# A change to a kernel

A Trainium2 kernel in raw Bass. Each change is traced through the code before it is run; then its result is given, and at the end why.

## The inputs

From the reference program:

~~~python
D_MODEL = 1024
BATCH = 1
SEQ = 512
DEPTH = 1
N_META = 16
EPS = 1e-6
D_FF = 2816
MLA_HEADS = 8
MLA_Q_RANK = 256
MLA_KV_RANK = 128
MLA_NOPE = 64
MLA_ROPE = 32
MLA_V = 64
ROPE_THETA = 10000.0
Q_BLOCK = 128
GDN_HEADS = 8
GDN_DK = 64
GDN_DV = 64
CONV_K = 4
CHUNK = 64
SPLITS = (MLA_Q_RANK, MLA_KV_RANK, MLA_ROPE,
          GDN_HEADS * GDN_DK, GDN_HEADS * GDN_DK, GDN_HEADS * GDN_DV,
          GDN_HEADS, GDN_HEADS, GDN_HEADS * GDN_DV,
          D_MODEL, D_MODEL)
D_IN = sum(SPLITS)
GDN_CONV_CH = 2 * GDN_HEADS * GDN_DK + GDN_HEADS * GDN_DV
HEAD_DIM = 64
D_MIX = D_MODEL
A_HEADS = D_MIX // 2 // HEAD_DIM
A_KV = A_HEADS // 4
B_HEADS = D_MIX // 2 // HEAD_DIM
B_KV = B_HEADS // 4
D_A = A_HEADS * HEAD_DIM
D_B = B_HEADS * HEAD_DIM
KV_A = A_KV * HEAD_DIM
KV_B = B_KV * HEAD_DIM
N_HEADS_TOTAL = A_HEADS + B_HEADS
SWA_WINDOW = 128
ATTN_BLOCK = 128
CMP_LEN = 32
CMP_STRIDE = 16
CMP_HIDDEN = 256
SEL_LEN = 64
SEL_TOPK = 16
NSA_WINDOW = 512
NSA_Q_CHUNK = 32
def setup_inputs(seed=0):
    out = dict(first_inputs(seed))
    for name, value in second_inputs(seed + 1).items():
        if name != "x":
            out[name + "_2"] = value
    return out
def setup_inputs(seed=0):
    import zlib
    import numpy as np
    out = dict(_drawn_inputs(seed))
    spreads = {}
    factors = {'ffn1_norm': 5.821,
     'mix_norm': 4.563,
     'q_norm': 8.0,
     'kv_norm': 8.0,
     'gdn_norm': 7.908,
     'ffn2_norm': 7.483,
     'final_norm': 2.902,
     'b_ada_2': 8.0,
     'norm_gain_2': 5.818,
     'b_nsa_gate_2': 8.0,
     'q_gain_a_2': 8.0,
     'k_gain_a_2': 8.0,
     'sinks_2': 49.783,
     'q_gain_b_2': 8.0,
     'k_gain_cmp_2': 8.0,
     'k_gain_sel_2': 8.0,
     'k_gain_win_2': 8.0,
     'cmp_pos_k_2': 8.0,
     'cmp_pos_v_2': 3.282,
     'w_cmp_k1_2': 5.766,
     'w_cmp_k2_2': 5.322,
     'rel_bias_2': 4.322}
    for name, (base, spread) in spreads.items():
        noise = np.random.default_rng([zlib.crc32(name.encode()), seed]).standard_normal(out[name].shape)
        drawn = base * np.exp(spread * noise) if base else spread * noise
        out[name] = __import__('jax').numpy.asarray(drawn.astype(out[name].dtype))
    for name, factor in factors.items():
        out[name] = (out[name] * factor).astype(out[name].dtype)
    return out
~~~

## The kernel

This version passes the check below. Parts that the changes do not touch are left out, as marked.

~~~python
import math
from contextlib import ExitStack
import numpy as np
import concourse.bass as bass
from concourse import mybir
P = 128
D_MODEL, SEQ, N_META, D_FF = 1024, 512, 16, 2816
EPS = 1e-6
KD = D_MODEL // P
T1 = N_META + SEQ
HT = T1 // 2
NH = 8
FJ = D_FF // P
FH = FJ // 2
QT = SEQ // P
CH = 64
NCH = (T1 + 48) // CH
PAD = NCH * CH - T1
NU = 4 * NCH
# ... lines 20 to 22 left out
LEVELS = 6
NCMP = 31
NEG = -1.0e30
SLOT = 2048
# ... lines 27 to 33 left out
START = {}
_n = 0
for _name, _c, _ in STREAM:
    START[_name] = _n
# ... lines 38 to 46 left out
    COLS[_name] = _n
    _n += _c
NCOLS = _n
TABS = {}
# ... lines 51 to 57 stand in the diff
NTAB = _n
GROUPS = 4 + 3 * QT
def build(nc, io):
    f32, f32r = mybir.dt.float32, mybir.dt.float32r
    ALU, ACT, AX = mybir.AluOpType, mybir.ActivationFunctionType, mybir.AxisListType
    ctx = ExitStack()
    def sem(name):
        return ctx.enter_context(nc.semaphore(name))
# ... lines 66 to 81 left out
    WHI = place("WHI", [P, 2, SLOT], f32r)
    WLO_AT = top[0] + 4 * SLOT
    WLO = place("WLO", [P, 2, SLOT], f32r)
# ... lines 85 to 87 left out
    CST = place("CST", [P, 8])
# ... lines 89 to 96 left out
    def region(start, *items):
        off, out = start, []
        for name, shape, dtype in items:
            out.append(at(name, shape, dtype, off))
            off += size(shape)
            assert off <= 229344, (name, off)
        return out + [off]
# ... lines 104 to 107 left out
    RSTD, SQ, _ = region(a_u, ("RSTD", [P, T1], f32), ("SQ", [P, KD, T1], f32))
    _, _, GH, GL, TANH, SILU, GF, ADA, SILUC, JUNK, SILUT, _ = region(
# ... lines 110 to 113 left out
    GHS, GLS, _ = region(a_u + size([P, T1]) + size([P, 48]), ("GHS", [P, FH, SEQ], f32r), ("GLS", [P, FH, SEQ], f32r))
    REV = TAB[0:16, TABS["oh"]:TABS["oh"] + 383]
    NROW = NCH * CH
    PR, CT, CTT, CHI, CLO, CF, a_w1 = region(
        a_u, ("PR", [P, 4, T1], f32), ("CT", [P, 2, T1], f32), ("CTT", [P, 2, T1], f32),
        ("CHI", [P, 3, T1], f32r), ("CLO", [P, 3, T1], f32r), ("CF", [P, 3, T1], f32))
    RQ, RK, _ = region(a_u + 8 * size([P, T1]) + size([P, 3, T1]), ("RQ", [P, T1], f32), ("RK", [P, T1], f32))
    ROT, a_rot = region(a_u + 4 * size([P, T1]), ("ROT", [P, 4, SEQ], f32))
# ... lines 122 to 132 stand in the diff
    OTH, OTL, a_tr = region(a_ot, ("OTH", [P, 4, SEQ], f32r), ("OTL", [P, 4, SEQ], f32r))
    GSQ, _ = region(a_tr - size([P, 8, T1]), ("GSQ", [P, 8, T1], f32))
    TR, a_prc = region(a_tr, ("TR", [40, 4, NROW], f32))
    EU, _ = region(a_tr, ("EU", U3, f32))
    PRC, GPB, _ = region(a_prc, ("PRC", [P, 12, NROW], f32), ("GPB", [P, NU], f32))
    CT1 = TAB[:, TABS["cos"]:TABS["cos"] + 2 * T1].rearrange("p (a b) -> p a b", a=2)
    GB, IT, VB, SV, SE, a_se = region(
        arena, ("GB", U3, f32), ("IT", U3, f32), ("VB", U3, f32), ("SV", [P, 2, 4, CH], f32),
        ("SE", [P, 4, CH], f32))
    assert a_se <= a_qk
    IX, QX, a_qx = region(WHI_AT + 4 * SLOT, ("IX", U3, f32), ("QX", U3, f32))
    assert a_qx <= WLO_AT + 4 * SEQ
    VTANH, _ = region(arena + 2 * size(U3), ("VTANH", [P, 4, T1], f32))
# ... lines 146 to 149 left out
    VN, _ = region(a_qk + 3 * size(U3), ("VN", [P, 2, 4, CH], f32))
    UL2, UH2, _ = region(a_prc + 12 * size([P, NROW]) - 2 * size([P, KD, SEQ]), ("UL2", [P, KD, SEQ], f32r),
                         ("UH2", [P, KD, SEQ], f32r))
    GOH, GOL, OSQ, OR, ZT, _ = region(
# ... lines 154 to 161 left out
    W1K, _ = region(a_v + 13 * size([P, SEQ]), ("W1K", [P, 16, 256], f32))
    W1V, _ = region(a_oc - size([P, QT, SEQ]) - size([P, 16, 256]), ("W1V", [P, 16, 256], f32))
    XP, _ = region(a_oc - size([P, QT, SEQ]), ("XP", [P, 2, 16, 64], f32))
    HTN, HCT, _ = region(a_oc, ("HTN", [P, 256], f32), ("HCT", [P, 256], f32))
    CPT, _ = region(a_oc, ("CPT", [NCMP, 2, NH, P], f32))
# ... lines 167 to 170 left out
    KSQ, KRS, _ = region(a_psq, ("KSQ", [P, 32], f32), ("KRS", [P, 32], f32))
    PSQ, PRS = (TAB[:, TABS[x]:TABS[x] + 2 * SEQ].rearrange("p (a b) -> p a b", a=2) for x in ("cos", "lvl"))
    CPB, _ = region(a_v, ("CPB", [P, 4 * NH, NCMP], f32))
    YH, YL, _ = region(arena, ("YH", [P, KD, SEQ], f32r), ("YL", [P, KD, SEQ], f32r))
    PB2, PTS2, NM2, RS2, RI2, NMF, _ = region(
        a_oc, ("PB2", [P, 2, 2, SEQ], f32), ("PTS2", [P, 2, 2, SEQ], f32), ("NM2", [P, 12 * NH], f32),
        ("RS2", [P, 12 * NH], f32), ("RI2", [P, 12 * NH], f32), ("NMF", [P, 2, 16], f32))
    OB, YF, _ = region(a_v, ("OB", [P, SEQ], f32), ("YF", [P, SEQ], f32))
    DSB = KEEP[:, 0:SEQ]
    PS = ctx.enter_context(nc.psum_tensor("PS", [P, 8, 512], f32))
    def tab(name, a=0, b=None):
        b = b if b is not None else P
        return TAB[:, TABS[name] + a:TABS[name] + b]
    def col(name, k=0, n=1):
        return COL[:, COLS[name] + k:COLS[name] + k + n]
    IDENT, ONES, BONES = tab("ident"), tab("ones"), tab("bones")
    EPS_AP = CST[:, 0:1]
# ... lines 188 to 210 left out
    def halves(ap):
        return ap.rearrange("p (a b) -> p a b", a=2)
# ... lines 213 to 216 left out
    hi_rdy, lo_rdy = sem("weights_hi_ready"), sem("weights_lo_ready")
    mm_done, evac = sem("chunk_multiplied"), sem("chunk_evacuated")
# ... lines 219 to 230 left out
    uq_ps, q_act, kn_ps, k_act, kr_rdy, rot_rdy, kr_in = (sem(x) for x in (
        "q_tile_in_psum", "q_nope_copied", "k_tile_in_psum", "k_nope_copied", "k_rope_ready", "q_rope_read", "k_rope_products"))
    s_ps, max_rdy, exp_rdy = sem("scores_in_psum"), sem("max_ready"), sem("exp_ready")
    pt_ps, pt_rdy, pv_done = sem("probs_t_in_psum"), sem("probs_t_ready"), sem("values_done")
# ... lines 235 to 237 left out
    l_sq, l_ss, l_r = sem("qk_conv_squared"), sem("qk_conv_summed"), sem("qk_conv_logs")
# ... lines 239 to 260 left out
    kc_ps, kc_f, kc_sq, kc_ss, kc_r, kc_rdy = (sem(x) for x in (
        "cmp_kv_psum", "cmp_kv_copied", "cmp_k_squared", "cmp_k_summed", "cmp_k_rstd", "cmp_k_ready"))
    cs_ps, cs_z, cs_e, cs_p, ct_ps, ct_ev, co_ps, co_rdy = (sem(x) for x in (
        "cmp_scores", "cmp_shifted", "cmp_exp", "cmp_probs", "cmp_probs_t", "cmp_probs_t_ready",
# ... lines 265 to 272 stand in the diff
        "far_min_ready"))
    U0, I0, G0 = 4 * NH, 4 * QT, QT
    class Chain:
        def __init__(self, eng, s):
# ... lines 277 to 288 left out
        after = chunk_width(ORDER[at_ + 1], 0) if at_ + 1 < len(ORDER) else 0
# ... lines 290 to 330 left out
    def spans(c0, w):
        return [(c0, w)] if w <= 512 else [(c0, w // 2), (c0 + w // 2, w // 2)]
    def pieces(w):
        return [(0, w, 0)] if w <= 512 else [(0, HT, 512 - HT), (HT, HT, 0)]
    def head_pairs():
        out = []
        for qi in range(QT):
            for b, kind in enumerate(("A", "sel", "win")):
# ... lines 339 to 341 left out
                    out.append(dict(qi=qi, b=b, kind=kind, j=j, first=first, w=w, near=min(w, 2 * P),
                                    group=3 * qi + b, last=j == 3))
        return out
    PAIRS = head_pairs()
# ... lines 346 to 351 stand in the diff
            return PS[:, 2 * p:2 * p + 2, :].rearrange("p a b -> p (a b)")[:, a:b]
        return PS[:, 2 * (i % 2) + p, a:b]
    block = ctx.enter_context(nc.Block())
    @block.sync
    def _(sp):
# ... lines 357 to 362 left out
        def load(name):
            def body(n, j, turn, slot, nxt):
                if isinstance(n, int) and n == 0:
                    return
                if not isinstance(n, int) or n >= 2:
                    sp.wait_ge(lo_rdy, n)
# ... lines 369 to 376 left out
        def spread_rows():
            sp.wait_ge(gt_d, 6)
            sp.dma_start(io["rows"][0], RW[B8, 0, :]).then_inc(row_st, 16)
            sp.dma_start(io["rows"][1], RW[A8, 1, :]).then_inc(row_st, 16)
            sp.wait_ge(row_st, 32)
            for i, (t, landed) in enumerate(((EU, kx_ld), (QX, qx_ld))):
                if i:
                    sp.wait_ge(kn_ps, 4)
# ... lines 385 to 397 left out
        for j in range(4):
            sp.wait_ge(evac, n0 + j + 1)
            sp.dma_start(io["out"][2 * j:2 * j + 2].rearrange("k p t -> p k t"),
                         H[:, 2 * j:2 * j + 2, N_META:T1]).then_inc(out_st, 16)
        sp.wait_ge(out_st, 64)
    @block.gpsimd
    def _(pool):
# ... lines 405 to 413 left out
        pool.wait_ge(mm_done, START["uq"])
# ... lines 415 to 441 left out
    def _(pe):
        mm = nc.tensor.matmul
        def mm3(out, slot, c, hi, lo, first, last, w=P):
            mm(out, WHI[:, slot, c:c + w], hi, start=first, stop=False)
            mm(out, WLO[:, slot, c:c + w], hi, start=False, stop=False)
            return mm(out, WHI[:, slot, c:c + w], lo, start=False, stop=last)
# ... lines 448 to 468 left out
        def ffn(f, c0, w):
            hi, lo = parts(3 * f)
            gh, gl = hidden(f)
            for half in range(2):
                def up(n, j, turn, slot, nxt):
# ... lines 474 to 479 left out
                    for k in range(KD):
                        if isinstance(n, int) and n == 0:
                            pe.wait_ge(lo_rdy, 1 + k // (KD // 2))
# ... lines 483 to 490 left out
                    last.then_inc(mm_done, 1)
                def down(n, j, turn, slot, nxt):
                    pe.wait_ge(lo_rdy, n + 2)
# ... lines 494 to 499 left out
                    last.then_inc(mm_done, 1)
# ... lines 501 to 516 left out
        def project(v, inside=None):
            c0, w = NORMS[v]
            hi, lo = parts(v)
            def body(n, j, turn, slot, nxt):
                pe.wait_ge(lo_rdy, n + 2)
# ... lines 522 to 524 left out
                for k in range(KD):
# ... lines 526 to 532 left out
                    for t in range(2):
                        for b, (a, m, c) in enumerate(pieces(w)):
                            last = mm3(PS[:, 4 * slot + (2 if w > 512 else 1) * t + b, c:c + m], slot,
                                       (t * KD + k) * P, hi[:, k, a:a + m], lo[:, k, a:a + m],
                                       k == 0, k == KD - 1)
                last.then_inc(mm_done, 1)
# ... lines 539 to 541 left out
            if j in (3, 5):
                pe.wait_ge(c_r, j // 2)
            into(n, j, turn, slot, nxt)
        stream(pe, "w1", with_latents, straight=True)
# ... lines 546 to 592 stand in the diff
                   IDENT[:, 32:P].rearrange("p (i c) -> p i c", i=3)[:, :, 0:NH], start=True, stop=True)
            for t in range(4):
                last = mm(PS[:, 6, P + NCH * t:P + NCH * (t + 1)],
                          TAB[R8, TABS["sel"] + t * P:TABS["sel"] + (t + 1) * P],
# ... lines 597 to 611 left out
                    last = mm(bank(2), cvu(1, u, p), i64, start=True, stop=True)
            last.then_inc(pr_ps, 1)
        def latent_attention():
            n = len(LATENT)
# ... lines 616 to 624 stand in the diff
                    for p in range(2):
                        h = x["j"] + 4 * p
                        if 0 < i < WIDE:
                            pe.wait_ge(exp_rdy, 2 * (i - 1) + p + 1)
                        q = QH[0:96, h, P * x["qi"]:P * (x["qi"] + 1)]
# ... lines 630 to 654 stand in the diff
                    x, s = LATENT[i - 3], (i - 3) % 2
                    pe.wait_ge(pt_rdy, i - 2)
                    pe.wait_ge(pc_rdy1, i - 2)
                    if i == 3:
# ... lines 659 to 674 stand in the diff
                    pe.wait_ge(ri_rdy, g + 1)
                    pe.wait_ge(pt_rdy, i - 1)
                    for j in range(4):
                        for p in range(2):
                            f = RI1[:, NH * g + 2 * j + p:NH * g + 2 * j + p + 1].to_broadcast([P, CH])
                            last = mm(PS[CH * p:CH * (p + 1), 7, P * j:P * (j + 1)], f, IDENT, start=True, stop=True)
                    last.then_inc(den_ps, 1)
        def pair_attention():
            n = len(PAIRS)
            for i in range(n + 3):
                if i < n:
                    x, s = PAIRS[i], i % 2
                    if i >= 2:
                        pe.wait_ge(exp_rdy, U0 + 2 * (i - 1))
# ... lines 689 to 698 left out
                    last.then_inc(s_ps, 1)
                if 0 <= i - 2 < n:
                    x, s = PAIRS[i - 2], i % 2
                    for p in range(2):
                        pe.wait_ge(exp_rdy, U0 + 2 * (i - 2) + p + 1)
                        if i >= 3:
                            pe.wait_ge((pt_rdy, pc_rdy1)[p], I0 + i - 2)
# ... lines 706 to 708 left out
                        last.then_inc(pt_ps, 1)
                if 0 <= i - 2 < n and PAIRS[i - 2]["last"]:
                    g = PAIRS[i - 2]["group"]
                    pe.wait_ge(ri_rdy, G0 + g + 1)
                    if g:
                        pe.wait_ge(den_rdy, G0 + g)
# ... lines 715 to 719 left out
                if 0 <= i - 3 < n:
                    x, s = PAIRS[i - 3], (i - 3) % 2
                    pe.wait_ge(pt_rdy, I0 + i - 2)
                    pe.wait_ge(pc_rdy1, I0 + i - 2)
# ... lines 724 to 726 left out
                    for t in range(tiles_):
                        for p in range(2):
                            rows = slice(CH * p, CH * (p + 1))
                            v = VT[:, x["first"] + t, P * x["b"] + CH * p:P * x["b"] + CH * (p + 1)]
                            last = mm(PS[rows, 6, P * x["j"]:P * (x["j"] + 1)], v,
# ... lines 732 to 738 stand in the diff
        pe.wait_ge(pt_rdy, len(LATENT))
        pe.wait_ge(pc_rdy1, len(LATENT))
        pe.wait_ge(o_free, QT)
        for b in range(1, NB):
# ... lines 743 to 757 left out
        for g in range(NB // SIDE):
            for lv in range(LEVELS):
# ... lines 760 to 774 left out
                for x in range(SIDE if lv else 0):
                    b = SIDE * g + x
                    pe.wait_ge(ab_rdy, SIDE * ((LEVELS - 1) * g + lv - 1) + x + 1)
# ... lines 778 to 789 left out
            for x in range(SIDE):
                b = SIDE * g + x
                pe.wait_ge(t_rdy, SIDE * (LEVELS * (g + 1) - 1) + x + 1)
# ... lines 793 to 804 left out
        for n in range(NCH):
# ... lines 806 to 808 left out
            for t in range(4):
                for p in range(2):
                    rows, u, _ = tiles(t, p, 0)
# ... lines 812 to 815 left out
            if n < NCH - 1:
                for t in range(4):
                    for p in range(2):
                        rows, u, _ = tiles(t, p, 0)
# ... lines 820 to 824 left out
            for t in range(4):
                for p in range(2):
                    rows, u, _ = tiles(t, p, 0)
# ... lines 828 to 1003 left out
    def _(act):
        A = nc.scalar.activation
        chain = Chain(act, act_chain)
# ... lines 1007 to 1014 left out
        def rstd(out, sums, d, scale=1.0, eps=0):
# ... lines 1016 to 1019 left out
        def row_factors(v):
            c0, w = NORMS[v]
            act.wait_ge(ss_done, TURN[v])
            if v == 0:
                r = RSTD[:, :].rearrange("p (b e n) -> p e b n", b=2, e=2)
                for e in range(2):
                    last = A(r[:, e, :, :], PS[:, e:4:2, e * HT:e * HT + T1 // 4], ACT.Ln, bias=CST[:, 0:1],
                             scale=1.0 / D_MODEL)
# ... lines 1028 to 1068 left out
        A(first_half(WHI, 0), first_half(RAW, 0), ACT.Copy).then_inc(hi_rdy, 1)
# ... lines 1070 to 1072 left out
        A(first_half(WHI, 1), first_half(RAW, 1), ACT.Copy).then_inc(hi_rdy, 1)
# ... lines 1074 to 1080 left out
        A(SILUT[:, :], SILUC[:, :], ACT.Tanh, scale=0.5).then_inc(ct_rdy, 1)
        ready_for_rstd()
        ffn(0, 0, T1)
        def conv_tanh(c):
            for t in (2 * c - 4, 2 * c - 3):
# ... lines 1086 to 1088 left out
                A(CTT[:, t % 2, :], CT[:, t % 2, :], ACT.Tanh, scale=0.5).then_inc(cv_t, 1)
        def conv_squares(c):
            t = 2 * c - 4
            act.wait_ge(cv_s, t + 2)
            A(GSQ[:, t:t + 2, :], PRC[:, t:t + 2, PAD:], ACT.Square).then_inc(l_sq, 2)
        def latents(j):
# ... lines 1095 to 1098 left out
            if j == 4:
                act.wait_ge(gt_d, 1)
                A(TR[R8, 2:4, :], TR[R8, 2:4, :], ACT.Exp).then_inc(gt_a, 1)
                A(CST[R8, 2:3], COL[R8, COLS["alog"]:COLS["alog"] + 1], ACT.Exp).then_inc(gt_a, 1)
                act.wait_ge(gt_a, 2)
                A(TR[R8, 2:4, :], TR[R8, 2:4, :], ACT.Ln, bias=1.0).then_inc(gt_a, 1)
# ... lines 1105 to 1108 left out
            if j == 5:
                act.wait_ge(c_f, 1)
                A(CHI[:, :, :], CF[:, :, :], ACT.Copy).then_inc(c_hi, 1)
# ... lines 1112 to 1120 left out
        stream(act, "w1", with_conv, straight=True)
        n = START["uq"]
        hi_part(n + 1, 1, (n + 1) // 2, WIDTH["ukv"])
        act.wait_ge(kr_in, 3)
# ... lines 1125 to 1147 stand in the diff
                if 0 <= i - 2 < n:
                    w, s = LATENT[i - 2]["w"], i % 2
# ... lines 1150 to 1159 stand in the diff
                        c = 2 * i + p
                        act.wait_ge(max_rdy, c + 1)
                        A(PB1[:, s, p, 0:x["n"]], scores(i, p, 0, x["n"]), ACT.Exp, bias=NM1[:, c:c + 1],
                          scale=-1.0, accum_out=RS1[:, c:c + 1]).then_inc(exp_rdy, 1)
                if 0 <= i - 2 < n and LATENT[i - 2]["last"]:
                    g = LATENT[i - 2]["g"]
# ... lines 1166 to 1168 left out
                    A(DSB1[:, :], PS[:, 7, :], ACT.Copy).then_inc(den_rdy, 1)
# ... lines 1170 to 1174 left out
                if i == 13:
                    act.wait_ge(px_d, 2)
                    A(EU[:, :, :], EU[:, :, :], ACT.Exp).then_inc(eu_a, 1)
                if i == n + 1:
                    act.wait_ge(px_d, 5)
                    for b in range(NB):
                        A(units(IT, b), units(IX, b), ACT.Exp).then_inc(it_a, 1)
                if 0 <= i - 4 < n and LATENT[i - 4]["last"]:
                    qi = LATENT[i - 4]["qi"]
                    act.wait_ge(ot_f, LATENT[i - 4]["g"] + 1)
                    A(OTH[:, 0:4, P * qi:P * (qi + 1)], OTF1[:, :].rearrange("p (f q) -> p f q", f=4),
                      ACT.Copy).then_inc(ot_hi, 1)
        def pair_attention():
            n = len(PAIRS)
            ys = 0
            for i in range(n + 5):
                if 0 <= i - 2 < n:
                    w = PAIRS[i - 2]["w"]
                    act.wait_ge(pt_ps, U0 + 2 * (i - 2) + 1)
                    if i >= 4:
                        act.wait_ge(pv_done, I0 + i - 3)
                    A(PTS2[:, i % 2, 0, 0:w], PS[:, 4, 0:w], ACT.Copy).then_inc(pt_rdy, 1)
                if 0 <= i - 2 < n and PAIRS[i - 2]["last"]:
# ... lines 1198 to 1201 left out
                    A(DSB, PS[:, 7, :], ACT.Copy).then_inc(den_rdy, 1)
                if i < n:
                    x, s = PAIRS[i], i % 2
                    for p in range(2):
                        c = NH * x["group"] + 2 * x["j"] + p
                        act.wait_ge(max_rdy, U0 + 2 * i + p + 1)
                        if i >= 2:
                            act.wait_ge(pt_ps, U0 + 2 * (i - 2) + p + 1)
                        A(PB2[:, s, p, 0:x["w"]], PS[:, 2 - 2 * s + p, 0:x["w"]], ACT.Exp, bias=NM2[:, c:c + 1],
                          scale=-1.0, accum_out=RS2[:, c:c + 1]).then_inc(exp_rdy, 1)
# ... lines 1212 to 1214 left out
                if 0 <= i - 4 < n and PAIRS[i - 4]["last"] and PAIRS[i - 4]["kind"] != "sel":
# ... lines 1216 to 1219 left out
                    A(YH[:, f:f + 4, P * x["qi"]:P * (x["qi"] + 1)],
                      YF[:, :].rearrange("p (f q) -> p f q", f=4), ACT.Copy).then_inc(ot_hi, 1)
# ... lines 1222 to 1379 left out
    def _(dve):
        V = nc.vector
        chain = Chain(dve, dve_chain)
        TT, STT, TS = V.tensor_tensor, V.scalar_tensor_tensor, V.tensor_scalar
# ... lines 1384 to 1392 left out
        def low(v, k):
            c0, w = NORMS[v]
            dve.wait_ge(uh_rdy, KD * ROUND[v] + k + 1)
            hi, lo = parts(v)
# ... lines 1397 to 1590 left out
        def gate_columns():
# ... lines 1592 to 1600 left out
            TS(GPA[:, 1, :], GPA[:, 1, :], -1.0, -math.log(2.0), ALU.mult, ALU.add).then_inc(gt_d, 1)
            TT(GPA[:, 4, :], GPA[:, 3, :], GPA[:, 0, :], ALU.subtract).then_inc(gt_d, 1)
        def with_conv(n, j, turn, slot, nxt):
# ... lines 1604 to 1621 left out
            if j == 5:
                dve.wait_ge(c_hi, 1)
                TT(CLO[:, :, :], CF[:, :, :], CHI[:, :, :].bitcast(f32), ALU.subtract).then_inc(c_lo, 1)
# ... lines 1625 to 1641 left out
        dve.wait_ge(evac, START["uq"])
        n = START["uq"]
        scale = -float(96) ** -0.5
        cos, sin = tab("cos", 0, T1), tab("sin", 0, T1)
        dve.wait_ge(cv_s, 8)
        dve.wait_ge(uq_ps, 4)
        for r in range(2):
            STT(ROT[:, r, :], PS[:, r, 0:SEQ], scale, cos[:, N_META:T1], ALU.mult, ALU.mult)
            last = STT(ROT[:, 2 + r, :], PS[:, 2 + r, 0:SEQ], scale, sin[:, N_META:T1], ALU.mult, ALU.mult)
        last.then_inc(rot_rdy, 1)
        dve.wait_ge(rot_rdy, 1)
        for h in range(NH):
# ... lines 1654 to 1691 stand in the diff
                    dve.wait_ge(pt_ps, 2 * (i - 2) + 2)
                    if i >= 4:
                        dve.wait_ge(pv_done, i - 3)
                    V.tensor_copy(PTS1[:, i % 2, 1, 0:w], PS[:, 5, 0:w]).then_inc(pc_rdy1, 1)
                value_taps(i)
                if 0 <= i - 5 < n and LATENT[i - 5]["last"]:
                    qi = LATENT[i - 5]["qi"]
                    sl = slice(P * qi, P * (qi + 1))
                    dve.wait_ge(ot_hi, LATENT[i - 5]["g"] + 1)
                    TT(OTL[:, 0:4, sl], OTF1[:, :].rearrange("p (f q) -> p f q", f=4),
                       OTH[:, 0:4, sl].bitcast(f32), ALU.subtract).then_inc(ot_lo, 1)
                if 0 <= i - 3 < n and LATENT[i - 3]["last"]:
                    g = LATENT[i - 3]["g"]
                    dve.wait_ge(pv_done, i - 2)
                    dve.wait_ge(den_rdy, g + 1)
                    TT(OTF1[:, :], PS[:, 6, :], DSB1[:, :], ALU.mult).then_inc(o_free, 1)
                    dve.wait_ge(o_free, g + 1)
                    dve.sem_inc(ot_f, 1)
        def pair_attention():
            n = len(PAIRS)
            fars = ys = 0
            def tiles4(ap):
                return ap.rearrange("p (f q) -> p f q", f=4)
            for i in range(n + 6):
# ... lines 1716 to 1727 stand in the diff
                        z = PS[:, 2 - 2 * s + p, w - near:w]
                        first = NSINK[:, h:h + 1] if x["kind"] == "A" else NMF[:, p, fars - 1:fars] if w > near else 3.0e38
                        bias = DT[:, (h if x["kind"] == "A" else 8 + h), 2 * P - near:2 * P]
                        V.tensor_tensor_reduce(z, z, bias, 1.0, first, ALU.add, ALU.min, NM2[:, c:c + 1])\
# ... lines 1732 to 1742 left out
                if 0 <= i - 1 < n and PAIRS[i - 1]["last"]:
# ... lines 1744 to 1746 left out
                    dve.wait_ge(exp_rdy, U0 + 2 * i)
# ... lines 1748 to 1756 left out
                if 0 <= i - 2 < n:
                    w = PAIRS[i - 2]["w"]
                    dve.wait_ge(pt_ps, U0 + 2 * (i - 2) + 2)
                    if i >= 4:
                        dve.wait_ge(pv_done, I0 + i - 3)
                    V.tensor_copy(PTS2[:, i % 2, 1, 0:w], PS[:, 5, 0:w]).then_inc(pc_rdy1, 1)
# ... lines 1763 to 1769 left out
                if 0 <= i - 3 < n and PAIRS[i - 3]["last"]:
                    x = PAIRS[i - 3]
                    g, qi = x["group"], x["qi"]
                    dve.wait_ge(pv_done, I0 + i - 2)
                    dve.wait_ge(den_rdy, G0 + g + 1)
# ... lines 1775 to 2076 left out
        dve.sem_inc(evac, 1)
        next_lo(n + 1, (n + 1) % 2, WIDTH["wi"])
        dve.wait_ge(mm_done, n + 2)
# ... lines 2080 to 2087 left out
        dve.wait_ge(mm_done, n + 1)
# ... lines 2089 to 2091 left out
        def last_product(n, j, turn, slot, nxt):
            next_lo(n, slot, nxt)
            dve.wait_ge(mm_done, n + 1)
# ... lines 2095 to 2105 left out
def tables():
    t = np.zeros((P, NTAB), np.float32)
    def put(name, a):
        t[:a.shape[0], TABS[name]:TABS[name] + a.shape[1]] = a
# ... lines 2110 to 2121 left out
    put("mB", np.where(dist >= 0, 0, -NEG))
    n = np.arange(NCMP)
    ok = np.stack([(16 * n[None] + 31) <= (P * q + p[:, None]) for q in range(QT)], 1).reshape(P, -1)
    put("cneg", np.where(ok, 0, NEG))
    put("c01", ok.astype(np.float32))
    s, c = (p % CH)[:, None], np.arange(CH)[None]
    put("i64", (s == c).astype(np.float32))
    put("mlater", np.where(c >= s, 0, NEG))
    hs = np.zeros((P, 4, NH), np.float32)
# ... lines 2131 to 2136 stand in the diff
    for h in range(NH):
        sel[h, P * (h // 2) + CH * (h % 2):P * (h // 2) + CH * (h % 2 + 1)] = 1
    sel[32:40] = sel[64:72] = sel[0:8]
    put("sel", sel)
    d = 255 - np.arange(383)
    nn = np.maximum(d, 0)
    nf = np.maximum(nn, 1).astype(np.float32)
    large = 16 + (np.log(nf / np.float32(16)) / np.float32(np.log(8.0)) * np.float32(16)).astype(np.int32)
# ... lines 2145 to 2155 left out
def lay_out(x):
# ... lines 2157 to 2179 left out
    uq = x["w_uq"][0].reshape(256, NH, 96)
    rope = uq[:, :, 64:96]
    swap = np.concatenate([rope[:, :, 16:32], rope[:, :, 0:16]], axis=2)
    a["uq"] = tiled(np.concatenate([uq[:, :, 0:64].reshape(256, 512), rope.reshape(256, 256),
                                    swap.reshape(256, 256)], axis=1)).transpose(1, 0, 2).reshape(1, P, SLOT)
    ukv = x["w_ukv"][0].reshape(P, NH, 128)
# ... lines 2186 to 2205 left out
    def put(name, v):
        c[:, COLS[name]:COLS[name] + v.shape[1]] = v
# ... lines 2208 to 2211 left out
    for name, key in (("gdn", "gdn_norm"), ("qa", "q_gain_a_2"), ("qb", "q_gain_b_2"), ("ka", "k_gain_a_2"),
                      ("ks", "k_gain_sel_2"), ("kw", "k_gain_win_2"), ("kc", "k_gain_cmp_2")):
        put(name, np.tile(x[key][0], 2)[:, None])
# ... lines 2215 to 2222 left out
def program(nc, shapes):
# ... lines 2224 to 2226 left out
    io["rows"] = nc.dram_tensor("rows", [2, NH, NCH * CH], mybir.dt.float32).ap()
# ... lines 2228 to 2239 left out
~~~

## The check

Each version is built for the chip and then run in the instruction-level simulator with its race detector on. The run must end, and the outputs must be finite and agree with the reference within bounds. A version can fail by a data race, a semaphore race, a deadlock, NaN or inf, wrong values, a read of memory that it has not written, or a refusal by the build. The simulator fills memory that was never written with NaN and refuses most reads of bytes that still belong to an earlier tile.

## Change 1, to the kernel above

~~~diff
--- before.py
+++ after.py
@@ -51,7 +51,7 @@
 _n = 0
 for _name, _c in [("ident", 128), ("ones", 128), ("bones", 128), ("cos", T1), ("sin", T1),
                   ("mA", 256), ("mB", 256), ("cneg", 4 * NCMP), ("c01", 4 * NCMP), ("i64", CH),
-                  ("mlater", CH), ("hs", 4 * NH), ("lvl", LEVELS * CH), ("sel", 4 * 128),
+                  ("mlater", CH), ("hs", 4 * NH), ("hm", NH), ("lvl", LEVELS * CH), ("sel", 4 * 128),
                   ("oh", 383)]:
     TABS[_name] = _n
     _n += _c
@@ -122,11 +122,12 @@
     KROT = PR
     QH, KH, a_qk = region(arena, ("QH", [96, NH, SEQ], f32), ("KH", [96, NH, T1], f32))
     assert a_qk <= a_u
-    VM, PB1, PTS1, PTM, DSB1, OTF1, NM1, RS1, RI1, NMF1, a_at1 = region(
+    VM, PB1, PTS1, PTM, PM, ZERO, DSB1, OTF1, NM1, RS1, RI1, NMF1, a_at1 = region(
         a_qk, ("VM", [P, 5, SEQ], f32), ("PB1", [P, 2, 2, T1], f32), ("PTS1", [P, 2, 2, SEQ], f32),
-        ("PTM", [N_META, 2, 2, P], f32), ("DSB1", [P, SEQ], f32), ("OTF1", [P, SEQ], f32),
+        ("PTM", [P, P], f32), ("PM", [P, 2, NH, N_META], f32), ("ZERO", [P, P], f32r), ("DSB1", [P, SEQ], f32), ("OTF1", [P, SEQ], f32),
         ("NM1", [P, 4 * NH], f32), ("RS1", [P, 4 * NH], f32), ("RI1", [P, 4 * NH], f32),
         ("NMF1", [P, 4 * NH], f32))
+    CHM, _ = region(a_qk, ("CHM", [P, 2, P], f32r))
     RW, GPA, a_rw = region(a_at1, ("RW", [P, 3, NROW], f32), ("GPA", [P, 5, NU], f32))
     a_ot = arena + 74752
     assert a_rw <= a_ot and a_w1 <= a_ot and a_rot <= a_at1
@@ -265,8 +266,8 @@
         "cmp_o_psum", "cmp_o_ready"))
     out_st, cs_n = sem("out_stored"), sem("cmp_probs_scaled")
     sink_s, se_rdy = sem("sink_shifted"), sem("state_decayed")
-    vm_rdy, fm_rdy, row_st, kx_ld, qx_ld, px_d = (sem(x) for x in (
-        "value_tile_copied", "latent_far_min_ready", "gate_rows_stored", "k_rows_spread",
+    kv_rdy, row_st, kx_ld, qx_ld, px_d = (sem(x) for x in (
+        "key_or_value_copied", "gate_rows_stored", "k_rows_spread",
         "q_rows_spread", "exponents_shifted"))
     pc_rdy1, ri_rdy, den_ps, den_rdy, ob_rdy, far_rdy = (sem(x) for x in (
         "pair_probs_copied_1", "factors_ready", "factors_t_psum", "factors_t_ready", "branch_sum_ready",
@@ -346,6 +347,8 @@
     LATENT = [dict(g=g, qi=QT - 1 - g, j=j, w=P * (QT - g), n=N_META + P * (QT - g), last=j == 3)
               for g in range(QT) for j in range(4)]
     WIDE = sum(x["n"] > SEQ for x in LATENT)
+    def scored(i, p):
+        return 2 * i + p + 1 if i < WIDE else WIDE + i + 1
     def scores(i, p, a, b):
         x = LATENT[i]
         if x["n"] > SEQ:
@@ -546,47 +549,52 @@
         pe.wait_ge(evac, START["uq"] - 1)
         pe.wait_ge(lo_rdy, START["uq"] + 2)
         pe.wait_ge(c_lo, 1)
-        for t in (4, 5, 6, 7, 2, 3, 0, 1):
-            if t == 2:
-                pe.wait_ge(evac, START["uq"])
-                pe.wait_ge(l_sq, 8)
-                for b, (a, m) in enumerate(spans(0, T1)):
-                    for g in range(4):
-                        for i in range(2):
-                            last = mm(PS[32 + 32 * i:40 + 32 * i, 4 + b, 0:m], tab("hs", NH * g, NH * (g + 1)),
-                                      GSQ[:, 4 * i + g, a:a + m], start=g == 0, stop=g == 3)
-                last.then_inc(l_ss, 1)
-            elif t == 0:
-                pe.wait_ge(l_r, 2)
+        def up_query(t):
             for k in range(2):
                 last = mm3(PS[:, (t + 4) % 8, 0:SEQ], 0, (2 * t + k) * P, CHI[:, k, N_META:T1],
                            CLO[:, k, N_META:T1], k == 0, k == 1)
             last.then_inc(uq_ps, 1)
+        def up_key(t, b0):
+            for b, (a, m) in enumerate(spans(0, T1)):
+                last = mm3(PS[:, b0 + b, 0:m], 1, t * P, CHI[:, 2, a:a + m], CLO[:, 2, a:a + m], True, True)
+            last.then_inc(kn_ps, 1)
+        def up_value(t, b):
+            out = PS[:, b, 0:SEQ]
+            a = N_META + P * (t - 1)
+            hi, lo = (c[:, 2, a:a + P] for c in (CHI, CLO)) if t else (CHM[:, i, :] for i in range(2))
+            mm(out, hi, WHI[:, 1, SEQ:2 * SEQ], start=True, stop=False)
+            mm(out, lo, WHI[:, 1, SEQ:2 * SEQ], start=False, stop=False)
+            mm(out, hi, WLO[:, 1, SEQ:2 * SEQ], start=False, stop=True).then_inc(kn_ps, 1)
+        for t in (4, 5, 6, 7):
+            up_query(t)
+        pe.wait_ge(evac, START["uq"])
+        for t in (2, 3):
+            up_query(t)
+        pe.wait_ge(l_sq, 8)
+        for b, (a, m) in enumerate(spans(0, T1)):
+            for g in range(4):
+                for i in range(2):
+                    last = mm(PS[32 + 32 * i:40 + 32 * i, 4 + b, 0:m], tab("hs", NH * g, NH * (g + 1)),
+                              GSQ[:, 4 * i + g, a:a + m], start=g == 0, stop=g == 3)
+        last.then_inc(l_ss, 1)
+        pe.wait_ge(lo_rdy, START["ukv"] + 2)
+        pe.wait_ge(rot_rdy, 1)
+        up_key(1, 2)
+        up_key(0, 0)
+        pe.wait_ge(q_act, 4)
+        up_key(3, 6)
+        pe.wait_ge(l_r, 2)
+        for t in (0, 1):
+            up_query(t)
+        pe.wait_ge(kv_rdy, 2)
+        up_key(2, 2)
         pe.wait_ge(uq_ps, 8)
         pe.sem_inc(mm_done, 1)
-        pe.wait_ge(lo_rdy, START["ukv"] + 2)
-        for t in (0, 1, 3, 2):
-            if t == 0:
-                pe.wait_ge(rot_rdy, 1)
-            elif t >= 2:
-                pe.wait_ge(q_act, 4 if t == 3 else 8)
-            for b, (a, m) in enumerate(spans(0, T1)):
-                last = mm3(PS[:, 2 * t + b, 0:m], 1, t * P, CHI[:, 2, a:a + m], CLO[:, 2, a:a + m],
-                           True, True)
-            last.then_inc(kn_ps, 1)
-        for t in range(5):
-            if t % 2 == 0:
-                pe.wait_ge(k_act, t + 2)
-            a = 0 if t == 0 else N_META + P * (t - 1)
-            mm(PS[:, (0, 1, 2, 3, 6)[t], 0:SEQ], CHI[:, 2, a:a + P], WHI[:, 1, SEQ:2 * SEQ], start=True, stop=False)
-            mm(PS[:, (0, 1, 2, 3, 6)[t], 0:SEQ], CLO[:, 2, a:a + P], WHI[:, 1, SEQ:2 * SEQ], start=False, stop=False)
-            mm(PS[:, (0, 1, 2, 3, 6)[t], 0:SEQ], CHI[:, 2, a:a + P], WLO[:, 1, SEQ:2 * SEQ], start=False, stop=True)\
-                .then_inc(kn_ps, 1)
-        pe.wait_ge(kn_ps, 9)
-        pe.sem_inc(mm_done, 1)
+        pe.wait_ge(q_act, 8)
+        for t in (1, 2):
+            up_value(t, 3 + t)
         def per_token():
             pe.wait_ge(gt_d, 6)
-            pe.wait_ge(vm_rdy, 5)
             for m in range(5):
                 w = min(P, NROW - P * m)
                 mm(PS[0:w, 6, 24 * m:24 * m + 24].rearrange("c (i h) -> c i h", i=3), RW[:, 0, P * m:P * m + w],
@@ -616,9 +624,7 @@
             for i in range(n + 3):
                 if i < n:
                     x, s = LATENT[i], i % 2
-                    if i == 0:
-                        pe.wait_ge(vm_rdy, 4)
-                    elif i == WIDE:
+                    if i == WIDE:
                         pe.wait_ge(exp_rdy, 2 * WIDE - 1)
                     elif i > WIDE:
                         pe.wait_ge(exp_rdy, 2 * (i - 1))
@@ -630,25 +636,37 @@
                         for k0, k1 in ((0, min(x["n"], SEQ)), (SEQ, x["n"])):
                             if k1 > k0:
                                 last = mm(scores(i, p, k0, k1), q, KH[0:96, h, k0:k1], start=True, stop=True)
-                    last.then_inc(s_ps, 1)
+                        if i < WIDE or p:
+                            last.then_inc(s_ps, 1)
+                if i == 0:
+                    pe.wait_ge(k_act, 2)
+                    for t in (3, 4):
+                        up_value(t, 3 + t)
                 if i == 1:
+                    pe.wait_ge(kv_rdy, 6)
+                    up_value(0, 4)
+                    pe.wait_ge(kv_rdy, 8)
                     per_token()
+                    pe.wait_ge(kn_ps, 9)
+                    pe.sem_inc(mm_done, 1)
                 if 0 <= i - 2 < n:
                     x, s = LATENT[i - 2], i % 2
                     for p in range(2):
                         pe.wait_ge(exp_rdy, 2 * (i - 2) + p + 1)
-                        if i >= 3:
+                        if i == 2:
+                            pe.wait_ge(kv_rdy, 10)
+                        else:
                             pe.wait_ge((pt_rdy, pc_rdy1)[p], i - 2)
                         for t in range(x["qi"] + 1):
                             last = nc.tensor.transpose(PS[:, 4 + p, t * P:(t + 1) * P],
                                                        PB1[:, s, p, N_META + t * P:N_META + (t + 1) * P], IDENT)
-                        if p == 0:
-                            last.then_inc(pt_ps, 1)
-                    if x["g"]:
-                        pe.wait_ge(den_rdy, x["g"])
-                    for p in range(2):
-                        last = nc.tensor.transpose(PS[0:N_META, 7, P * p:P * (p + 1)], PB1[:, s, p, 0:N_META], IDENT)
-                    last.then_inc(pt_ps, 1)
+                        last.then_inc(pt_ps, 1)
+                        if p == 0 and x["last"]:
+                            pe.wait_ge(pc_rdy1, i - 2)
+                            if x["g"]:
+                                pe.wait_ge(den_rdy, x["g"])
+                            nc.tensor.transpose(PS[:, 7, 0:P], PM[:, x["g"] % 2, :, :].rearrange("q h m -> q (h m)"),
+                                                IDENT)
                 if i == n + 1:
                     qk_products(0)
                 if 0 <= i - 3 < n:
@@ -659,16 +677,19 @@
                         pe.wait_ge(gp_ev, 2)
                     if x["j"] == 0 and x["g"]:
                         pe.wait_ge(o_free, x["g"])
+                    if x["j"] == 0:
+                        mm(PS[:, 6, :], ZERO[:, :], ZERO[:, :].unsqueeze(1).to_broadcast([P, 4, P]), start=True,
+                           stop=False)
                     for t in range(x["qi"] + 1):
                         for p in range(2):
                             h = x["j"] + 4 * p
-                            mm(PS[CH * p:CH * (p + 1), 6, P * x["j"]:P * (x["j"] + 1)],
-                               VM[:, 1 + t, CH * h:CH * (h + 1)], PTS1[:, s, p, t * P:(t + 1) * P],
-                               start=t == 0, stop=False)
-                    for p in range(2):
-                        h = x["j"] + 4 * p
-                        last = mm(PS[CH * p:CH * (p + 1), 6, P * x["j"]:P * (x["j"] + 1)],
-                                  VM[0:N_META, 0, CH * h:CH * (h + 1)], PTM[:, s, p, :], start=False, stop=True)
+                            last = mm(PS[CH * p:CH * (p + 1), 6, P * x["j"]:P * (x["j"] + 1)],
+                                      VM[:, 1 + t, CH * h:CH * (h + 1)], PTS1[:, s, p, t * P:(t + 1) * P],
+                                      start=False, stop=False)
+                    if x["last"]:
+                        for j in range(4):
+                            last = mm(PS[:, 6, P * j:P * (j + 1)], VM[:, 0, P * j:P * (j + 1)], PTM[:, :],
+                                      start=False, stop=j == 3)
                     last.then_inc(pv_done, 1)
                 if 0 <= i - 2 < n and LATENT[i - 2]["last"]:
                     g = LATENT[i - 2]["g"]
@@ -732,7 +753,8 @@
                                       PTS2[:, s, p, t * P:(t + 1) * P], start=t == 0, stop=t == tiles_ - 1)
                     last.then_inc(pv_done, 1)
         pe.wait_ge(kr_rdy, NH)
-        pe.wait_ge(k_act, NH)
+        pe.wait_ge(k_act, 4)
+        pe.wait_ge(kv_rdy, 4)
         latent_attention()
         def un(t, u, p):
             return t[CH * p:CH * (p + 1), u, :]
@@ -1125,23 +1147,29 @@
         for h in range(NH):
             A(KH[CH:96, h, :], KROT[CH:96, 0, :], ACT.Copy).then_inc(kr_rdy, 1)
         conv_squares(5)
+        scale = -float(96) ** -0.5
+        def copy_query(i, t):
+            act.wait_ge(uq_ps, 4 + i + 1)
+            for p in range(2):
+                A(QH[0:CH, 2 * t + p, :], PS[CH * p:CH * (p + 1), 4 + t, 0:SEQ], ACT.Copy,
+                  scale=scale).then_inc(q_act, 1)
+        def copy_key(i, t, b):
+            act.wait_ge(kn_ps, i)
+            for p in range(2):
+                A(halves(KH[0:CH, 2 * t + p, :]), PS[CH * p:CH * (p + 1), b:b + 2, 0:HT], ACT.Copy).then_inc(k_act, 1)
+        copy_query(0, 2)
+        copy_query(1, 3)
+        chain(A(CST[:, 3:4], EPS_AP, ACT.Ln))
         act.wait_ge(gt_d, 4)
         act.wait_ge(l_ss, 1)
         for i, rows in enumerate((R8, A8)):
             A(RW[R8, i, PAD:].rearrange("p (b n) -> p b n", b=2), PS[rows, 4:6, 0:HT], ACT.Ln,
               bias=CST[rows, 4 + i:5 + i], scale=64.0 if i == 0 else 1.0).then_inc(l_r, 1)
         chain(A(CST[:, 3:4], EPS_AP, ACT.Exp))
-        scale = -float(96) ** -0.5
-        for i, t in enumerate((2, 3, 0, 1)):
-            act.wait_ge(uq_ps, 4 + i + 1)
-            for p in range(2):
-                A(QH[0:CH, 2 * t + p, :], PS[CH * p:CH * (p + 1), 4 + t, 0:SEQ], ACT.Copy,
-                  scale=scale).then_inc(q_act, 1)
-        for i, t in enumerate((0, 1, 3, 2)):
-            act.wait_ge(kn_ps, i + 1)
-            for p in range(2):
-                A(halves(KH[0:CH, 2 * t + p, :]), PS[CH * p:CH * (p + 1), 2 * t:2 * t + 2, 0:HT],
-                  ACT.Copy).then_inc(k_act, 1)
+        copy_key(3, 3, 6)
+        copy_query(2, 0)
+        copy_query(3, 1)
+        copy_key(4, 2, 2)
         def latent_attention():
             n = len(LATENT)
             for i in range(n + 4):
@@ -1150,10 +1178,11 @@
                     act.wait_ge(pt_ps, 2 * (i - 2) + 1)
                     if i >= 4:
                         act.wait_ge(pv_done, i - 3)
-                    A(PTS1[:, s, 0, 0:w], PS[:, 4, 0:w], ACT.Copy)
+                    last = A(PTS1[:, s, 0, 0:w], PS[:, 4, 0:w], ACT.Copy)
                     act.wait_ge(pt_ps, 2 * (i - 2) + 2)
-                    A(PTM[:, s, :, :], PS[0:N_META, 7, 0:2 * P].rearrange("m (p q) -> m p q", p=2), ACT.Copy)\
-                        .then_inc(pt_rdy, 1)
+                    if LATENT[i - 2]["last"]:
+                        last = A(PTM[:, :], PS[:, 7, 0:P], ACT.Copy)
+                    last.then_inc(pt_rdy, 1)
                 if i < n:
                     x, s = LATENT[i], i % 2
                     for p in range(2):
@@ -1654,38 +1683,72 @@
             rows = slice(32 * (h % 4), 32 * (h % 4) + 32)
             last = TT(QH[CH:96, h, :], ROT[rows, h // 4, :], ROT[rows, 2 + h // 4, :], ALU.add)
         chain(last)
+        for i, t in enumerate((1, 0)):
+            dve.wait_ge(kn_ps, i + 1)
+            for p in range(2):
+                V.tensor_copy(halves(KH[0:CH, 2 * t + p, :]), PS[CH * p:CH * (p + 1), 2 * t:2 * t + 2, 0:HT])\
+                    .then_inc(kv_rdy, 1)
         gate_exponents()
         dve.wait_ge(q_act, NH)
         dve.sem_inc(evac, 1)
         dve.wait_ge(kr_rdy, NH)
-        dve.wait_ge(kn_ps, 5)
-        V.tensor_copy(VM[0:N_META, 0, :], PS[0:N_META, 0, 0:SEQ]).then_inc(vm_rdy, 1)
-        for t in range(1, 5):
-            dve.wait_ge(kn_ps, 5 + t)
-            V.tensor_copy(VM[:, t, :], PS[:, (0, 1, 2, 3, 6)[t], 0:SEQ]).then_inc(vm_rdy, 1)
-        dve.wait_ge(vm_rdy, 5)
-        dve.sem_inc(evac, 1)
+        for i, c in enumerate((CHI, CLO)):
+            last = V.tensor_copy(CHM[:, i, :].rearrange("k (r m) -> k r m", r=NH),
+                                 c[:, 2, 0:N_META].bitcast(f32).unsqueeze(1).to_broadcast([P, NH, N_META]))
+        last.then_inc(kv_rdy, 1)
+        TS(ZERO[:, :], IDENT, 0.0, None, ALU.mult)
+        def value_tile(t):
+            if t:
+                dve.wait_ge(kn_ps, 4 + t)
+                V.tensor_copy(VM[:, t, :], PS[:, 3 + t, 0:SEQ]).then_inc(kv_rdy, 1)
+            else:
+                dve.wait_ge(kn_ps, 9)
+                TT(VM[:, 0, :].rearrange("r (j p d) -> r p j d", j=4, p=2),
+                   PS[:, 4, 0:SEQ].rearrange("r (p j d) -> r p j d", p=2, j=4),
+                   tab("hm", 0, NH).rearrange("r (p j) -> r p j", p=2).unsqueeze(3).to_broadcast([P, 2, 4, CH]),
+                   ALU.mult).then_inc(kv_rdy, 1)
         def latent_attention():
             n = len(LATENT)
+            value_tile(1)
             for i in range(n + 6):
                 if i < n:
                     x, s = LATENT[i], i % 2
                     w = x["n"]
-                    both = PS[:, 0:4:2, 0:w - P] if w > SEQ else PS[:, 2 * s:2 * s + 2, 0:w - P]
-                    dve.wait_ge(s_ps, i + 1)
-                    V.tensor_reduce(NMF1[:, 2 * i:2 * i + 2], both, AX.X, ALU.min).then_inc(fm_rdy, 1)
-                    dve.wait_ge(fm_rdy, i + 1)
-                    for p in range(2):
+                    def minima(p):
                         c = 2 * i + p
                         z = scores(i, p, w - P, w)
+                        dve.wait_ge(far_rdy, scored(i, p))
                         V.tensor_tensor_reduce(z, z, tab("mB", P, 2 * P), 1.0, NMF1[:, c:c + 1], ALU.add, ALU.min,
                                                NM1[:, c:c + 1]).then_inc(max_rdy, 1)
+                    if i < WIDE:
+                        for p in range(2):
+                            c = 2 * i + p
+                            dve.wait_ge(s_ps, scored(i, p))
+                            V.tensor_reduce(NMF1[:, c:c + 1], scores(i, p, 0, w - P), AX.X, ALU.min).then_inc(far_rdy, 1)
+                            minima(p)
+                    else:
+                        dve.wait_ge(s_ps, scored(i, 1))
+                        V.tensor_reduce(NMF1[:, 2 * i:2 * i + 2], PS[:, 2 * s:2 * s + 2, 0:w - P], AX.X, ALU.min)\
+                            .then_inc(far_rdy, 1)
+                        for p in range(2):
+                            minima(p)
+                if i == 0:
+                    value_tile(2)
+                    value_tile(3)
+                if 0 <= i - 1 < n:
+                    x = LATENT[i - 1]
+                    dve.wait_ge(exp_rdy, 2 * i)
+                    V.tensor_copy(PM[:, x["g"] % 2, x["j"]:NH:4, :], PB1[:, (i - 1) % 2, :, 0:N_META])
                 if 0 <= i - 1 < n and LATENT[i - 1]["last"]:
                     g = LATENT[i - 1]["g"]
                     sums = RS1[:, NH * g:NH * (g + 1)]
                     dve.wait_ge(exp_rdy, 2 * i)
                     V.reciprocal(RI1[:, NH * g:NH * (g + 1)], sums).then_inc(ri_rdy, 1)
                 if i == 1:
+                    value_tile(4)
+                    value_tile(0)
+                    dve.wait_ge(kv_rdy, 10)
+                    dve.sem_inc(evac, 1)
                     gate_columns()
                 if 0 <= i - 2 < n:
                     w = LATENT[i - 2]["w"]
@@ -1716,12 +1779,12 @@
                 if i < n:
                     x, s = PAIRS[i], i % 2
                     w, near = x["w"], x["near"]
-                    dve.wait_ge(s_ps, I0 + i + 1)
+                    dve.wait_ge(s_ps, I0 + WIDE + i + 1)
                     if w > near:
                         V.tensor_reduce(NMF[:, :, fars], PS[:, 2 - 2 * s:4 - 2 * s, 0:w - near], AX.X, ALU.min)\
                             .then_inc(far_rdy, 1)
                         fars += 1
-                        dve.wait_ge(far_rdy, fars)
+                        dve.wait_ge(far_rdy, I0 + WIDE + fars)
                     for p in range(2):
                         h = x["j"] + 4 * p
                         c = NH * x["group"] + 2 * x["j"] + p
@@ -2131,6 +2194,7 @@
     for i in range(4):
         hs[0:CH, i, 2 * i] = hs[CH:P, i, 2 * i + 1] = 1
     put("hs", hs.reshape(P, 4 * NH))
+    put("hm", (p[:, None] // N_META == np.arange(NH)[None]).astype(np.float32))
     put("lvl", np.concatenate([((s // (2 << l) == c // (2 << l)) & (s // (1 << l) % 2 == 0)
                                 & (c // (1 << l) % 2 == 1)).astype(np.float32) for l in range(LEVELS)], 1))
     sel = np.zeros((72, 4 * P), np.float32)
~~~

### Trace

1. Hunks in order.
 - TABS gains "hm", 8 columns.
 - PTM becomes [P,P]. PM, ZERO and CHM (alias at a_qk) are new.
 - vm_rdy and fm_rdy go. kv_rdy is new, and far_rdy also serves the latent minima.
 - scored(i,p) is new.
 - PE: queries, keys and values are reordered over banks 0-7 (kn_ps, uq_ps, l_r, q_act, kv_rdy). Value tiles 3, 4 and 0 move into latent trips 0 and 1.
 - PE latent: s_ps per head for the wide trips, PM transpose into bank 7, ZERO matmul opening bank 6, the meta products once per group.
 - ACT: query and key copies reordered, PTM copied only on "last".
 - DVE: key copies 1 and 0, CHM, ZERO, value_tile, minima, PM. The pair threshold of s_ps shifts by WIDE, that of far_rdy by I0 + WIDE.
 - tables() puts "hm".

2. Counts. NCH=9, NU=36, T1=528, WIDE=4 (n=528 for g=0 only). Latent s_ps is 4*2+12=20, and the pair wait `I0 + WIDE + i + 1` starts at 21. scored(3,1)=8 and scored(4,1)=9 agree with the PE increments. far_rdy is 8+12=20, and `I0 + WIDE + fars` starts at 21. These close.

3. Banks before attention. Queries 4-7 fill banks 0-3, which DVE reads before `rot_rdy` 1. Queries 2,3 fill 6,7; the sums fill 4,5. up_key(1,2) and up_key(0,0) follow rot_rdy. up_key(3,6) follows q_act 4, after ACT has read banks 6 and 7. Queries 0,1 in 4,5 follow l_r 2. up_key(2,2) follows kv_rdy 2, the two copies of key tile 1 from banks 2,3. Values 1,2 in 4,5 follow q_act 8. No unordered bank reuse here.

4. Could this order lock up? DVE waits kn_ps 1 and 2 before gate_exponents. PE issues those keys without waiting for q_act or l_r. ACT puts query copies 2,3 before its gt_d 4 wait, so q_act 4 arrives. Nothing printed forms a cycle; the bodies of gate_exponents and the kr_in producer are left out.

5. kn_ps order is key1, key0, key3, key2, V1, V2, V3, V4, V0 = 1..9. The ACT waits 3 and 4, the DVE waits `4 + t`, and the SP wait of 4 all match. QX starts 4*SLOT+9216=17408 bytes past WHI_AT and ends at 26624, the first 512 columns of WLO slot 1. The value products read columns 512 on. This closes.

6. kv_rdy: keys 1-4, CHM 5, V1 6, V2 7, V3 8, V4 9, V0 10. PE trip 1 waits 6 before value 0 enters bank 4, and 8 before per_token enters bank 6. Trip 2 waits 10 before the transposes enter 4 and 5. DVE trip 1 needs scores(1), which PE issues earlier in its trip 1. This closes.

7. Space of the changed region, from a_qk. QH is 16384 and KH 16896 bytes, so a_qk = arena+33280. VM runs 33280-43520, PB1 to 51968, PTS1 to 60160, PTM to 60672, PM to 61696, ZERO to 62208, DSB1 to 64256, OTF1 to 66304, the four small ones to 66816 (all from arena). The old PTM took 2048 bytes and PTM+PM+ZERO take 512+1024+512=2048, so a_at1 does not move.

8. Do these bytes belong to something still being read? CHI starts at a_u + 4*2112 + 2*4224 = a_u+16896, and CLO at a_u+23232. The line defining a_u is left out, but printed asserts give a_qk <= a_u and a_u+35904 <= arena+74752. `hi[:, k, a:a + m]` over KD=8 and T1 shows a hi/lo pair of 16896 bytes each; a pair placed from arena gives a_u = arena+33792. Then CHI chunk 2 is 54912-57024, CLO chunk 1 is 59136-61248, and CLO chunk 2 is 61248-63360.

9. ZERO, 61696-62208, then lies on CLO[:, 2, 112:240]. Who still reads CLO[:, 2]? `up_key(2, 2)` reads all 528 columns. up_value(1) reads 16..143 and up_value(2) reads 144..271 as `lo`.

10. What orders `TS(ZERO[:, :], IDENT, 0.0, None, ALU.mult)` after them? The DVE waits before it are kn_ps 2, `dve.wait_ge(q_act, NH)` and `dve.wait_ge(kr_rdy, NH)`. q_act 8 needs uq_ps 8, the increment of up_query(1). On PE, up_key(2), V1 and V2 all come after up_query(1). up_value(1) itself waits for q_act 8, the very value that frees DVE, so the two engines leave that point together. DVE meets kn_ps 5 only in value_tile(1), after the TS. No printed wait covers the write; one inside gate_exponents would have to name kn_ps 6, which PE reaches only behind `q_act, 8`. gate_exponents is left out, but the printed waits give nothing. The Trainium skill says engines run in parallel and meet only through semaphores, so this is an unordered write against reads. The zeros could also remove low parts of the latent columns.

11. Does the finding depend on a_u? CLO chunk 2 starts at a_u+27456, so the overlap holds for any a_u below arena+34752. The hi/lo pair puts it at 33792. A larger a_u would fall on finished CLO chunks, or again on CHI chunk 2 near the upper bound.

12. The other new writes. CHM at 33280-34304 touches PR (KROT), whose readers end with kr_rdy 8; value_tile(0) overwrites CHM after kn_ps 9. PM slot 0 (60672-61184) is written in DVE trip 1 over CLO chunk 1, which only queries read. PB1 slot 1 reaches CHI chunk 0, also finished. PTS1 over CHI chunk 2 is written from trip 2, after V0. Only ZERO collides with live data.

13. PM handshake. PM of pair i-2 is copied in DVE trip i-1, ahead of pc_rdy1 = i-2, which PE awaits. All 8 heads of a group are filled by j=0..3. PE overwrites bank 7 only after `den_rdy` of the previous group. This closes.

14. Bank 6: the ZERO matmul with start=True covers all four quadrants and 512 columns, and later products use start=False. The Trainium skill's PSUM page has these accumulate where the bit is set, so the sums are right. The "hm" mask keeps row 16r+m to head r, matching PM order. This closes.

15. Weighing: counts, banks and accumulation close. The ZERO write over CLO[:, 2, 112:240], with up_key(2), V1 and V2 unordered against it, is the first fault and exists on every schedule, given the a_u derived in step 8. A detector should report a data race; wrong values would be only its consequence.

Verdict before the run: it fails with a data race (chance of passing: 14 in 100).

### Result

The version failed with a data race.

~~~text
RaceCondition: Single-core race (core 0)
WRITE(ZERO_98) without proper synchronization with prior op READ(CLO_86) which is PE instruction #4037, but this WRITE is only synchronized with PE instructions through #4034.
Prior Instruction I-3354 :  PE Matmult out=[dt.float32@PS_set+1024:[[4096, 128], [1, 264]]] in=[dt.float32r@CLO_86_set+1056:[[1584, 128], [1, 264]], dt.float32r@WHI_51_set+2304:[[4096, 128], [1, 128]]] start_tensor_calc=False stop_tensor_calc=True tile_size=(128, 128) tile_position=(0, 0) 
Current Instruction I-11755 : DVE TensorScalarPtr out=[dt.float32r@ZERO_98_set:[[128, 128], [1, 128]]] in=[dt.float32@TAB_53_set:[[3647, 128], [1, 128]], 0] op0=AluOpType.mult reverse0=False op1=AluOpType.bypass reverse1=False apply_transpose=False is_tensor_scalar_addr=False is_scalar_tensor_tensor=False is_tensor_tensor_scan=False negate_second_output=False 
~~~

## Trying a fix

Steps 9 and 10 already found this fault. `WRITE(ZERO_98)` is the `TS`; #4037 is the third product of `up_key(2, 2)`, reading `CLO[:, 2, 0:264]`. The known #4034 ends `up_query(1)`. ZERO needs a later position: after `value_tile(0)`, whose `kn_ps` 9 covers every latent product.

~~~diff
--- before.py
+++ after.py
@@ -1697,5 +1697,4 @@
                                  c[:, 2, 0:N_META].bitcast(f32).unsqueeze(1).to_broadcast([P, NH, N_META]))
         last.then_inc(kv_rdy, 1)
-        TS(ZERO[:, :], IDENT, 0.0, None, ALU.mult)
         def value_tile(t):
             if t:
@@ -1748,4 +1747,5 @@
                     value_tile(4)
                     value_tile(0)
+                    TS(ZERO[:, :], IDENT, 0.0, None, ALU.mult)
                     dve.wait_ge(kv_rdy, 10)
                     dve.sem_inc(evac, 1)
~~~

At DVE trip 1, `kn_ps` 9 has ordered all reads of CHI, CLO and CHM by the key and value products before the write. PE first reads ZERO in trip 3, behind `pc_rdy1` 1, which DVE raises in trip 2 after the write. No count or space total moves, and no new wait can deadlock. A second fault may have been hidden, in bytes shared with left-out code or in later banks; the printed handshakes close, so passing is likelier. Chance of passing: 77 in 100.

The patched version passed the check.

The pass confirms that the moved `TS` follows the conflicting reads and precedes the first use of ZERO; the patched version was not run on a chip. The patch cures the fault, adds no wait and gives up nothing of the change. `kn_ps` 9 is later than the derived layout needs: after `value_tile(2)` in trip 0, `kn_ps` 6 would already cover the reads of `CLO[:, 2, 112:240]`. That place was not run.

## Why change 1 failed

The deciding rule is in the Trainium skill's architecture page: engines run in parallel and meet only through semaphores. A count, here passed on through ACT, orders DVE behind PE only up to and including the PE instruction that raised it.

Before the change, by the layout of steps 7 and 8, these bytes lay in the old PTM. ACT wrote it only from latent trip 2, behind `pt_ps`, and PE raised that count after all its key and value products. ZERO took the bytes without that order. A chip is exposed too: zeros could replace low parts still to be multiplied (not run).

The trace in hindsight. Steps 8 to 10 decided it: the overlap, the later readers, and waits that stop at `up_query(1)`. Step 8 inferred a_u = arena+33792, because its line is left out; the message confirms that ZERO overlaps CLO chunk 2, though not that exact address. Step 10 left open the body of `gate_exponents`; the message's limit on PE shows that it supplies no wait that reaches the conflicting read. The patched version supports the counts, banks and PM handshake of steps 2 to 6, 13 and 14 in the simulator.

To carry over. When a change adds a tile, a constant included, inside a region aliased with operands still in use, find the last accesses to those bytes on each other engine, and check that the waits before its first write reach past them and not merely past an earlier product of the same phase.
